# A change to a kernel

A Trainium2 kernel in Tile for eight cores. Each change is traced through the code before it is run; then its result is given, and at the end why.

## The inputs

From the reference program:

~~~python
D_MODEL = 2048
BATCH = 1
SEQ = 256
DEPTH = 2
N_A_LAYERS = DEPTH // 2
N_B_LAYERS = DEPTH - N_A_LAYERS
EPS = 1e-6
SSM_EXPAND = 2
D_INNER = SSM_EXPAND * D_MODEL
SSM_HEAD_DIM = 64
SSM_HEADS = D_INNER // SSM_HEAD_DIM
SSM_GROUPS = 8
SSM_HEADS_PER_GROUP = SSM_HEADS // SSM_GROUPS
D_STATE = 128
CONV_WIDTH = 4
SSD_CHUNK = 128
D_BC = SSM_GROUPS * D_STATE
D_XBC = D_INNER + 2 * D_BC
D_IN_PROJ = D_INNER + D_XBC + SSM_HEADS
ATT_HEAD_DIM = 128
ATT_HEADS = D_MODEL // ATT_HEAD_DIM
D_ATT = ATT_HEADS * ATT_HEAD_DIM
Q_BLOCK = 128
FFN_MULT_OF = 256
D_FF = -(-8 * D_MODEL // (3 * FFN_MULT_OF)) * FFN_MULT_OF
kernel_name = 'yoco_mamba2_fox_hybrid'
~~~

The reference program's inputs, by name, type and shape, before any split over the cores:

~~~text
x: bfloat16 [1, 256, 2048]
a_norm_w: bfloat16 [1, 2048]
a_in_proj: bfloat16 [1, 2048, 10304]
a_conv_w: bfloat16 [1, 4, 6144]
a_conv_b: bfloat16 [1, 6144]
a_dt_bias: bfloat16 [1, 64]
a_A_log: bfloat16 [1, 64]
a_D: bfloat16 [1, 64]
a_gnorm_w: bfloat16 [1, 4096]
a_out_proj: bfloat16 [1, 4096, 2048]
kv_norm_w: bfloat16 [2048]
w_kvf: bfloat16 [2048, 4112]
b_f: bfloat16 [16]
k_norm_w: bfloat16 [128]
b_norm_w: bfloat16 [1, 2048]
w_q: bfloat16 [1, 2048, 2048]
q_norm_w: bfloat16 [1, 128]
w_o: bfloat16 [1, 2048, 2048]
ffn_norm_w: bfloat16 [2, 2048]
w_gate_up: bfloat16 [2, 2048, 11264]
w_down: bfloat16 [2, 5632, 2048]
~~~

## The kernel

This version passes the check below. Parts that the changes do not touch are left out, as marked.

~~~python
import concourse.bass as bass
import concourse.tile as tile
from concourse import mybir
F32 = mybir.dt.float32
F16 = mybir.dt.float16
BF = mybir.dt.bfloat16
ACT = mybir.ActivationFunctionType
ALU = mybir.AluOpType
AX = mybir.AxisListType
G8 = [list(range(8))]
EPS = 1e-6
NSLOT = 13
# ... lines 13 to 18 stand in the diff
        "a_out_proj": (None, c, None),
        "w_down": (None, c, None),
        "w_q": (None, None, c),
        "w_o": (None, c, None),
    }
def kernel(tc, ins, outs):
    nc = tc.nc
    V, S, T, Pq, SP = nc.vector, nc.scalar, nc.tensor, nc.gpsimd, nc.sync
    from contextlib import ExitStack
    with ExitStack() as es:
        es.enter_context(tc.manual_schedule())
        pool = lambda n, b, **k: es.enter_context(tc.tile_pool(name=n, bufs=b, **k))
        cst = pool("cst", 1)
        wp = pool("wp", NSLOT)
        tmp = pool("tmp", 1)
        psb = pool("psb", 1, space=bass.MemoryType.PSUM)
        share = {}
        for h in range(2):
            for n, g in (("xt", "A"), ("snd", "A"), ("xT", "B"), ("gg", "C"), ("y", "C"), ("lgs", "C"), ("sz", "D"), ("t1_", "D"),
                         ("dec", "E"), ("jk", "E"), ("t2_", "E"), ("xa", "F"), ("act", "F"), ("xn", "G"), ("gb", "G"), ("yn", "H"), ("qk", "H"),
                         ("yT", "I"), ("pT", "I"), ("xdt", "J"), ("pn", "J"), ("gt", "L"), ("yo", "L"), ("zt", "L"), ("xk", "N"), ("u5", "N"), ("gs", "M"), ("et", "M"), ("xw", "M")):
                share[f"{n}{h}"] = f"{g}{h}"
        def tt(shape, dt, name):
            return tmp.tile(shape, dt, name=name, tag=share.get(name, name))
        bank_order = [7, 1, 3, 0, 2, 5, 4, 6]
        nbank = [0]
        def acc(dt=F32, b=None):
            if b is None:
                b = bank_order[nbank[0] % 8]
                nbank[0] += 1
            return psb.tile([128, 512], dt, name="acc", tag=f"b{b}")
        big = acc
        mm = lambda out, l, r, st, sp: T.matmul(out, lhsT=l, rhs=r, start=st, stop=sp, skip_group_check=True)
        S.preload_act_table_set("natural_log_exp_and_others")
        vec = cst.tile([16, 128], BF, name="vec")
        vecb = cst.tile([42, 128], BF, name="vecb")
        cw = cst.tile([5, 768], BF, name="cw")
# ... lines 56 to 58 left out
        S.dma_start(out=vec[:], in_=r2(ins["a_norm_w"][0, :]))
# ... lines 60 to 66 left out
        I32 = cst.tile([128, 128], F32, name="I32")
# ... lines 68 to 70 left out
        ps = nc.sync.partition_id()
# ... lines 72 to 79 left out
        for lo, n, src in ((0, 8, ins["a_dt_bias"][0:1, bass.ds(pp * 8, 8)]), (8, 8, ins["a_A_log"][0:1, bass.ds(pp * 8, 8)])):
            Pq.dma_start(out=rowv[:, lo:lo + n], in_=src)
        Pq.dma_start(out=rowv[:, 16:18], in_=ins["b_f"][bass.ds(pp * 2, 2)].unsqueeze(0))
        def late_loads():
# ... lines 84 to 94 left out
            Pq.dma_start(out=vecb[24:40, :], in_=r2(ins["b_norm_w"][0, :]))
            Pq.dma_start(out=vecb[40:41, :], in_=r2(ins["k_norm_w"][:]))
            Pq.dma_start(out=vecb[41:42, :], in_=r2(ins["q_norm_w"][0, :]))
        kp = lambda ap: ap.rearrange("(k p) c -> p k c", p=128)
        wdmas = []
        def wdma(out, in_, throttle=AHEAD):
            n = 2
            for d in out.shape:
                n *= d
            i = SP.dma_start(out=out, in_=in_).ins
            if throttle:
                left = throttle - n
                for name, m in reversed(wdmas):
                    left -= m
                    if left < 0:
                        tc.add_manual_dep(i, name, mybir.DependencyInfo(mybir.DependencyClass.Sync, mybir.DependencyReason.DATA), reason="queue depth")
                        break
            wdmas.append((i.name, n))
        def wtile():
            return wp.tile([128, WSLOT], BF, name="w", tag="w")
        def load_cols(src, col, n=256, throttle=AHEAD, parts=None):
            t = wtile()[:, 0:16 * n].rearrange("p (k c) -> p k c", k=16)
            for i in range(4):
                for lo, sz, c in (parts or ((0, n, col),)):
                    wdma(t[:, 4 * i:4 * i + 4, lo:lo + sz], kp(src[i * 512:(i + 1) * 512, bass.ds(c, sz)]), throttle)
            return [t[:, i, :] for i in range(16)]
        ip = ins["a_in_proj"][0]
        wdtt = cst.tile([128, 16, 8], BF, name="wdt")
        wfb = cst.tile([128, 16, 2], BF, name="wfb")
        wbc = load_cols(ip, 0, 256, False, ((0, 128, ps * 128 + 8192), (128, 128, ps * 128 + 9216)))
        wdma(wdtt[:], kp(ip[:, bass.ds(ps * 8 + 10240, 8)]), False)
        wxs = [load_cols(ip, ps * 512 + 4096 + i * 256, 256, False) for i in range(2)]
        wz = [load_cols(ip, ps * 512 + i * 256, 256, False) for i in range(2)]
        def load_rows(src, nfull, last, throttle=AHEAD):
            res = []
            n = nfull + (1 if last else 0)
            for g in range((n + 1) // 2):
# ... lines 132 to 148 stand in the diff
                for g in range(6):
                    n = 3 if g < 5 else 1
                    if p == 0:
                        ts.append(wtile()[:].rearrange("p (k c) -> p k c", k=3))
# ... lines 153 to 163 stand in the diff
        T.transpose(q[:, 0:16], vec[:], Ibf[0:16, 0:16])
        V.tensor_copy(anw[:], q[:, 0:16])
        def rsq(out, ss, n):
            w = out.shape[1]
            t = tt([128, 4], F32, name="rsqt")
            Pq.tensor_scalar(out=t[:, 0:w], in0=ss, scalar1=1.0 / n, scalar2=EPS, op0=ALU.mult, op1=ALU.add)
            Pq.tensor_tensor(out=out, in0=t[:, 0:w], in1=mhalf[:, 0:w], op=ALU.pow)
        def softplus_tail(x, w, nm):
            t = tt([128, 8], F32, name="sp_" + nm)
            V.scalar_tensor_tensor(out=t[:, 0:w], in0=x, scalar=-1.0, in1=x, op0=ALU.mult, op1=ALU.max)
            S.activation(t[:, 0:w], t[:, 0:w], ACT.Exp, scale=-1.0)
            S.activation(t[:, 0:w], t[:, 0:w], ACT.Ln, bias=1.0)
            return t[:, 0:w]
        def bcast_rows(rst, nm, half=None, b=None):
            q = acc(F32, b)
            mm(q[:, 0:128], rst.to_broadcast([128, 128]), I32[:], True, True)
# ... lines 180 to 183 left out
            t2 = tt([128, 128], F16, name="rh_" + nm)
            S.copy(t2[:], q[:, 0:128])
            return t, t2
        rcvA = [cst.tile([128, 8, 256], F16, name=f"rcvA{h}") for h in range(2)]
        rcvG = [cst.tile([128, 8 * 129], F32, name=f"rcvG{h}") for h in range(2)]
        r32B = [t[:].rearrange("p (r c) -> p r c", r=8) for t in rcvG]
# ... lines 190 to 196 stand in the diff
            return bk, lambda m: bk[m // 4][:, (m % 4) * 128:(m % 4 + 1) * 128]
# ... lines 198 to 205 stand in the diff
        class Send:
            def __init__(self, h, scale=1.0):
                self.h, self.scale = h, scale
                self.snd = tt([128, 16, 128], F16, name=f"snd{h}")
            def evict(self, i, bank, eng):
                d = self.snd[:, 4 * i:4 * i + 4, :].rearrange("p a b -> p (a b)")
                if eng is S:
                    S.activation(d, bank[:], ACT.Copy, scale=self.scale)
                else:
                    V.tensor_scalar(out=d, in0=bank[:], scalar1=self.scale, scalar2=None, op0=ALU.mult)
            def go(self):
                s, dst = next(semi), rcvA[self.h][:]
                inc = cc.remote_dma_broadcast_einops(dst, self.snd[:].rearrange("p (s b) c -> p s (b c)", s=8), remote_sem=s, rearrange="R p S f -> S p R f")
                cc.wait_inc(s, inc, acquire=[dst])
        def send(bk, h, scale=1.0):
            x = Send(h, scale)
            for i in range(4):
                x.evict(i, bk[i], (V, S)[i % 2])
            x.go()
        def reduce(h):
            r = rcvA[h]
            t1 = tt([128, 4, 256], F16, name=f"t1_{h}")
            t2 = tt([128, 2, 256], F32, name=f"t2_{h}")
            V.tensor_tensor(out=t1[:], in0=r[:, 0:4, :], in1=r[:, 4:8, :], op=ALU.add)
            V.tensor_tensor(out=t2[:], in0=t1[:, 0:2, :], in1=t1[:, 2:4, :], op=ALU.add)
            V.tensor_tensor(out=t2[:, 0, :], in0=t2[:, 0, :], in1=t2[:, 1, :], op=ALU.add)
            hr = hres[h][:].rearrange("p a b -> p (a b)")
            V.tensor_tensor(out=hr, in0=hr, in1=t2[:, 0, :], op=ALU.add)
        rst = [None, None]
        def reduce_pe(h):
            q = acc()
            mm(q[:, 0:256], I32[:], hres[h][:].rearrange("p a b -> p (a b)"), True, False)
            for r in range(8):
                mm(q[:, 0:256], I16[:], rcvA[h][:, r, :], False, r == 7)
            return q
        def gather(h, nw, src=None):
            pl32 = tt([128, 129], F32, name=f"pl{h}")
            pl = pl32[:].bitcast(F16)
            sq = tt([128, 2, 128], BF, name=f"sq{h}")
            sv = hres[h][:].rearrange("p a b -> p (a b)") if src is None else src[:, 0:256]
            S.activation(sq[:].rearrange("p a b -> p (a b)"), sv, ACT.Square)
            if nw is None:
                V.tensor_copy(pl[:, 0:256], sv)
            else:
                for b in range(2):
                    V.tensor_scalar(out=pl[:, 128 * b:128 * b + 128], in0=sv[:, b * 128:(b + 1) * 128], scalar1=nw[:, b:b + 1], scalar2=None, op0=ALU.mult)
            q = acc()
            for b in range(2):
                mm(q[:, 0:1], sq[:, b, :], onesb[:, 0:1], b == 0, b == 1)
            V.tensor_copy(pl32[:, 128:129], q[:, 0:1])
            s = next(semi)
            inc = cc.remote_dma_broadcast_einops(r32B[h], pl32[:], remote_sem=s, repeat="R p f -> S p R f")
            cc.wait_inc(s, inc, acquire=[r32B[h]])
            if src is not None:
                V.tensor_copy(hres[h][:].rearrange("p a b -> p (a b)"), sv)
# ... lines 261 to 266 left out
        xT, xr, xch, xrb = [], [], [], []
# ... lines 268 to 279 left out
        for h in range(2):
            t = tt([128, 16, 128], F16, name=f"xT{h}")
            for j in range(4):
                q = acc(BF, (3, 4, 5, 6, 7, 2, 0, 1)[4 * h + j])
                for i in range(4):
                    T.transpose(q[:, i * 128:(i + 1) * 128], xt[h][:, (4 * j + i) * 128:(4 * j + i + 1) * 128], Ibf[:])
                if j != 3:
                    V.tensor_tensor(out=t[:, 4 * j:4 * j + 4, :], in0=q[:].rearrange("p (a b) -> p a b", a=4),
                                    in1=anw[:, 4 * j:4 * j + 4].unsqueeze(2).to_broadcast([128, 4, 128]), op=ALU.mult)
                else:
                    for i in range(4):
                        S.activation(t[:, 4 * j + i, :], q[:, i * 128:(i + 1) * 128], ACT.Copy, scale=anw[:, 4 * j + i:4 * j + i + 1])
            xT.append(t)
        x_sq(1)
        U32 = cst.tile([128, 128], F32, name="U32")
        Pq.affine_select(U32[:], ones32[:], [[1, 128]], ALU.is_ge, 0.0, base=0, channel_multiplier=-1)
        msk = cst.tile([128, 256], F32, name="msk")
        V.memset(msk[:], 0.0)
        Pq.affine_select(msk[:, 128:256], msk[:, 128:256], [[-1, 128]], ALU.is_ge, -1e30, base=0, channel_multiplier=1)
        mneg = cst.tile([128, 4, 128], BF, name="mneg")
# ... lines 300 to 302 left out
        I16 = cst.tile([128, 128], F16, name="I16")
        V.tensor_copy(I16[:], I32[:])
        UO = cst.tile([128, 256], F16, name="UO")
# ... lines 306 to 308 left out
        Uq = cst.tile([128, 128], F16, name="Uq")
        V.tensor_scalar(out=Uq[:], in0=U32[:], scalar1=0.25, scalar2=None, op0=ALU.mult)
        onesb = cst.tile([128, 128], BF, name="onesb")
        V.memset(onesb[:], 1.0)
        mhalf = cst.tile([128, 4], F32, name="mhalf")
        V.memset(mhalf[:], -0.5)
        x_rstd(0)
# ... lines 316 to 321 stand in the diff
        V.tensor_copy(cwT[:].rearrange("p (a b) -> p a b", a=6), q[:, 0:48].rearrange("p (a b) -> p a b", a=6)[:, :, 0:5])
        dg = wtile()[:, 0:3840].rearrange("p (a b) -> p a b", a=30)
        def diag(lo, hi):
            for i in range(5 * lo, 5 * hi):
# ... lines 326 to 336 stand in the diff
        bc = cst.tile([128, 18], F32, name="bc")
        q = acc(F32, 5)
        mm(q[:, 0:18], onesb[0:1, :], rowv[:], True, True)
        V.tensor_copy(bc[:], q[:, 0:18])
        dtb, bfv = bc[:, 0:8], bc[:, 16:18]
        aneg = cst.tile([128, 8], F32, name="aneg")
        S.activation(aneg[:], bc[:, 8:16], ACT.Exp)
        V.tensor_scalar(out=aneg[:], in0=aneg[:], scalar1=-1.0, scalar2=None, op0=ALU.mult)
        dcol = cst.tile([128, 4], F32, name="dcol")
        dD = cst.tile([128, 4, 128], F16, name="dD")
        def diag_d():
            V.tensor_scalar(out=dcol[:], in0=dcb[:], scalar1=0.5, scalar2=None, op0=ALU.mult)
            for j in range(4):
                V.tensor_scalar(out=dD[:, j, :], in0=I16[:], scalar1=dcol[:, j:j + 1], scalar2=None, op0=ALU.mult)
        dr = tt([128, 2, 8], F32, name="dtr")
        for h in range(2):
            V.scalar_tensor_tensor(out=dr[:, h, :], in0=bcp[h][:, 256:264], scalar=xr[h][:], in1=dtb, op0=ALU.mult, op1=ALU.add)
            xrb.append(bcast_rows(xr[h][:], f"x{h}", None, 6 + h))
        xn = [tt([128, 6, 132], F16, name=f"xn{h}") for h in range(2)]
        def xn_evict(h, src, j0, nb):
# ... lines 357 to 361 left out
            V.tensor_tensor(out=t[:, j0:j0 + nb, 3:131], in0=src.rearrange("p (a b) -> p a b", a=nb),
                            in1=xrb[h][:].unsqueeze(1).to_broadcast([128, nb, 128]), op=ALU.mult)
        fl = lambda t: t[:].rearrange("p a b -> p (a b)")
        sp = tt([128, 16], F32, name="sp_d")
        V.scalar_tensor_tensor(out=sp[:], in0=fl(dr), scalar=-1.0, in1=fl(dr), op0=ALU.mult, op1=ALU.max)
        S.activation(sp[:], sp[:], ACT.Exp, scale=-1.0)
        S.activation(sp[:], sp[:], ACT.Ln, bias=1.0)
        xn_evict(0, bcp[0][:, 0:256], 4, 2)
        dt2 = tt([128, 2, 8], F32, name="dt")
        V.scalar_tensor_tensor(out=fl(dt2), in0=fl(dr), scalar=0.0, in1=sp[:], op0=ALU.max, op1=ALU.add)
        av = tt([128, 2, 8], F32, name="av")
        V.tensor_tensor(out=av[:], in0=dt2[:], in1=aneg[:].unsqueeze(1).to_broadcast([128, 2, 8]), op=ALU.mult)
        xn_evict(1, bcp[1][:, 0:256], 4, 2)
        ah = tt([128, 16], F16, name="ah")
        V.tensor_scalar(out=ah[:], in0=fl(av), scalar1=-60000.0, scalar2=None, op0=ALU.max)
        V.tensor_scalar(out=fl(dt2), in0=fl(dt2), scalar1=0.5, scalar2=None, op0=ALU.mult)
        V.tensor_scalar(out=xch[0][:], in0=xr[0][:], scalar1=0.5, scalar2=None, op0=ALU.mult)
        V.tensor_scalar(out=xch[1][:], in0=xr[1][:], scalar1=0.5, scalar2=None, op0=ALU.mult)
# ... lines 380 to 392 left out
        ssd = [dict(), dict()]
# ... lines 394 to 400 left out
        def decay(h, banks):
# ... lines 402 to 405 left out
            S.activation(cbm[:], o, ACT.Copy, scale=0.25)
            if h == 0:
                q = acc(F16, 4)
                T.transpose(q[:, 0:128], xa[0][:, 4, :], I16[:])
                Bt = d["Bt"] = tt([128, 128], F16, name="Bt")
                S.activation(Bt[:], q[:, 0:128], ACT.Copy, scale=0.5)
            dec = d["dec"] = tt([128, 8, 128], F16, name=f"dec{h}")
            for g in range(2):
                q = acc(F32, banks[g])
                mm(q[:], Ibf[:], mneg[:].rearrange("p a b -> p (a b)"), True, False)
                for k in range(4):
                    i = 8 * h + 4 * g + k
                    mm(q[:, k * 128:(k + 1) * 128], ah[:, i:i + 1].to_broadcast([128, 128]), U16, False, True)
# ... lines 419 to 421 left out
        def decay_mul(h):
            d = ssd[h]
            if h == 0:
                w = d["w"] = tt([128, 8], F32, name="w0")
                V.tensor_copy(w[:], d["dec"][:, :, 127])
            V.tensor_tensor(out=d["dec"][:], in0=d["dec"][:], in1=d["cbm"][:].unsqueeze(1).to_broadcast([128, 8, 128]), op=ALU.mult)
        state16 = cst.tile([128, 512], F16, name="state16")
        b8 = lambda a: a.unsqueeze(2).to_broadcast([128, a.shape[1], 64])
        v8 = lambda a, n=8: a.rearrange("p (a b) -> p a b", a=n)
        xdt = [tt([128, 8, 64], F16, name=f"xdt{h}") for h in range(2)]
        def ssd_x(hs, c, b):
            q = acc(F16, b)
            for i, h in enumerate(hs):
                for j in range(2):
                    T.transpose(q[:, i * 256 + j * 128:i * 256 + (j + 1) * 128], xa[h][:, 2 * c + j, :], I16[:])
            for i, h in enumerate(hs):
                V.tensor_tensor(out=xdt[h][:, 4 * c:4 * c + 4, :], in0=v8(q[:, i * 256:i * 256 + 256], 4), in1=b8(dt2[:, h, 4 * c:4 * c + 4]), op=ALU.mult)
        xw = tt([128, 8, 64], F16, name="xw0")
        def ssd_w():
            Pq.tensor_tensor(out=xw[:], in0=xdt[0][:], in1=b8(ssd[0]["w"][:]), op=ALU.mult)
# ... lines 442 to 448 stand in the diff
            for j in range(4):
                mm(q[:, j * 128:(j + 1) * 128], xa[h][:, j, :], dD[:, j, :], j == 0, False)
            for k in range(8):
                mm(q[:, k * 64:(k + 1) * 64], d["dec"][:, k, :], xdt[h][:, k, :], False, True)
            y = tt([128, 8, 64], F32, name=f"y{h}")
            d["y2"] = fl(y)
            if h == 1:
                q2 = acc(F32, b2)
                mm(q2[:], xa[1][:, 5, :], state16[:], True, True)
# ... lines 458 to 460 left out
        def gate_z(h, z):
            d = ssd[h]
            e = tt([128, 512], F32, name=f"zt{h}")
            S.activation(e[:], z[:], ACT.Tanh, scale=xch[h][:])
            sz = d["sz"] = tt([128, 512], F32, name=f"sz{h}")
            V.scalar_tensor_tensor(out=sz[:], in0=e[:], scalar=1.0, in1=z[:], op0=ALU.add, op1=ALU.mult)
        def gate(h):
            d = ssd[h]
            y, sz = d["y2"], d["sz"]
            V.tensor_tensor(out=y, in0=d["yp"][:] if h == 0 else y, in1=sz[:], op=ALU.mult)
            ss = tt([128, 1], F32, name=f"yss{h}")
            r = d["yr"] = tt([128, 1], F32, name=f"yr{h}")
            S.activation(sz[:], y, ACT.Square, scale=xch[h][:], accum_out=ss[:])
            rsq(r[:], ss[:], 512)
        def gate_n(h):
            d = ssd[h]
            yn = d["yn"] = tt([128, 512], F16, name=f"yn{h}")
            V.tensor_scalar(out=yn[:], in0=d["y2"], scalar1=d["yr"][:], scalar2=xch[h][:], op0=ALU.mult, op1=ALU.mult)
        def gate_t(h, b):
            q = acc(F16, b)
            for j in range(4):
                T.transpose(q[:, j * 128:(j + 1) * 128], ssd[h]["yn"][:, j * 128:(j + 1) * 128], I16[:])
            yT = ssd[h]["yT"] = tt([128, 4, 128], F16, name=f"yT{h}")
            V.tensor_tensor(out=yT[:], in0=q[:].rearrange("p (a b) -> p a b", a=4), in1=gnw.unsqueeze(2).to_broadcast([128, 4, 128]), op=ALU.mult)
        xsp = [acc(F32, 2), acc(F32, 0)]
        def xs_mm(c, ks):
            for k in ks:
                for h in range(2):
                    for j in range(2):
                        mm(xsp[c][:, h * 256 + j * 128:h * 256 + (j + 1) * 128], wxs[c][k][:, j * 128:(j + 1) * 128], xT[h][:, k, :], k == 0 and h == 0 and j == 0, k == 15)
        zp = [None, None]
        def z_mm(h, ks):
            if zp[h] is None:
                zp[h] = acc(F32, (7, 2)[h])
            for k in ks:
                for c in range(2):
                    mm(zp[h][:, c * 256:(c + 1) * 256], xT[h][:, k, :], wz[c][k], k == 0 and c == 0, k == 15)
        wo = load_rows(ins["a_out_proj"][0], 4, 0, NEAR)
# ... lines 499 to 511 left out
        xs_mm(1, range(7, 12))
        decay_mul(0)
        ssd_x((0, 1), 0, 3)
        xs_mm(1, range(12, 16))
# ... lines 516 to 536 stand in the diff
        T.transpose(q[:, 0:42], vecb[:], Ibf[0:42, 0:42])
        S.copy(prm[:], q[:, 0:42])
        gnw = prm[:, 0:4]
# ... lines 540 to 556 stand in the diff
            for b in range(2):
                T.transpose(q[:, h * 256 + b * 128:h * 256 + (b + 1) * 128], xo[h][:, b * 128:(b + 1) * 128], Ibf[:])
# ... lines 559 to 565 stand in the diff
        class Ffn:
            def __init__(self, h, wg, wd):
                self.h, self.wg, self.wd = h, wg, wd
                self.b = [None] * 4
            def blk(self, i):
                r = rcvB[self.h]
                bi, j, lo = ([(0, j, j * 128) for j in range(4)] + [(1, 0, 512), (1, 1, 640), (1, 2, 1280)]
                             + [(2 + j // 2, j % 2, 768 + j * 128) for j in range(4)])[i]
                if j == 0:
                    self.b[bi] = acc()
                out = self.b[bi][:, j * 128:(j + 1) * 128]
                for k in range(16):
                    mm(out, self.wg[k][:, lo:lo + 128], r[:, k // 2, (k % 2) * 128:(k % 2 + 1) * 128], k == 0 and j == 0, k == 15)
            def scale_a(self):
                get_rst(self.h)
            def scale_b(self):
                self.rb, self.rh = bcast_rows(rst[self.h][:], f"f{self.h}", True)
            def act_g(self):
# ... lines 584 to 588 left out
                V.tensor_tensor(out=g[:], in0=b0[:].rearrange("p (a b) -> p a b", a=4), in1=self.rb[:].unsqueeze(1).to_broadcast([128, 4, 128]), op=ALU.mult)
                S.activation(t[:], g[:], ACT.Tanh, scale=0.5)
                V.scalar_tensor_tensor(out=gs[:], in0=t[:], scalar=1.0, in1=g[:], op0=ALU.add, op1=ALU.mult)
                V.tensor_tensor(out=gs[:], in0=gs[:], in1=self.rh[:].unsqueeze(1).to_broadcast([128, 4, 128]), op=ALU.mult)
            def act_u(self, i):
                sl = slice(2 * i, 2 * i + 2)
                V.tensor_tensor(out=self.act[:, sl, :], in0=self.b[2 + i][:, 0:256].rearrange("p (a b) -> p a b", a=2), in1=self.gs[:, sl, :], op=ALU.mult)
            def act_r(self):
# ... lines 597 to 599 left out
                eb = tt([128, 2, 128], F32, name=f"eb{h}")
                u5 = tt([64, 128], F32, name=f"u5{h}")
                V.tensor_tensor(out=gb[:], in0=self.b[1][:, 0:384].rearrange("p (a b) -> p a b", a=3), in1=self.rb[:].unsqueeze(1).to_broadcast([128, 3, 128]), op=ALU.mult)
                S.activation(eb[:], gb[:, 0:2, :], ACT.Tanh, scale=0.5)
# ... lines 604 to 624 stand in the diff
            def hk(self, k):
                return rcvB[self.h][:, k // 2, (k % 2) * 128:(k % 2 + 1) * 128]
            def proj(self, w):
                b = acc()
                for k in range(16):
                    mm(b[:, 0:w[k].shape[1]], self.hk(k), w[k], k == 0, k == 15)
# ... lines 631 to 635 left out
            def v_mm(self):
                self.v = self.proj(self.wv)
            def norm(self):
                h, kf, q = self.h, self.kf, self.q
                get_rst(h)
                r = rst[h]
# ... lines 642 to 648 left out
                for i in range(4):
                    S.activation(jk[:], (kf, q)[i // 2][:, (i % 2) * 128:(i % 2 + 1) * 128], ACT.Square, scale=r[:], accum_out=ss[:, i:i + 1])
# ... lines 651 to 654 left out
                S.activation(t[:], t[:], ACT.Exp, scale=-1.0)
                S.activation(t[:], t[:], ACT.Ln, bias=1.0)
                V.tensor_scalar(out=sc[:], in0=sc[:], scalar1=r[:], scalar2=None, op0=ALU.mult)
                for i, src in ((0, kf), (2, q)):
                    V.tensor_tensor(out=qk[:, i:i + 2, :], in0=src[:, 0:256].rearrange("p (a b) -> p a b", a=2),
# ... lines 660 to 666 stand in the diff
                for i in range(4):
                    T.transpose(q[:, i * 128:(i + 1) * 128], self.qk[:, i, :], I16[:])
                self.qT = tt([128, 2, 128], F16, name=f"qT{h}")
                q4 = q[:].rearrange("p (a b) -> p a b", a=4)
                V.tensor_scalar(out=kT[:, :, h * 128:(h + 1) * 128], in0=q4[:, 0:2, :], scalar1=knw, scalar2=None, op0=ALU.mult)
                V.tensor_scalar(out=self.qT[:], in0=q4[:, 2:4, :], scalar1=qnw, scalar2=128 ** -0.5, op0=ALU.mult, op1=ALU.mult)
            def logits(self):
                h = self.h
                n = self.n = 128 * (h + 1)
                lg = acc()
                for d in range(2):
                    mm(lg[:, d * 256:d * 256 + n], self.qT[:, d, :], kT[:, d, 0:n], d == 0, False)
                    if h == 1:
                        mm(lg[:, d * 256:d * 256 + 256], nh[0][:, d:d + 1].to_broadcast([128, 128]), UO[:], False, False)
                    mm(lg[:, d * 256 + n - 128:d * 256 + n], nh[h][:, d:d + 1].to_broadcast([128, 128]), U16, False, True)
                lgs = tt([128, 2, 256], F32, name=f"lgs{h}")
                mx = tt([128, 2], F32, name=f"mx{h}")
                lg3 = lg[:].rearrange("p (a b) -> p a b", a=2)
                mk = msk[:, 256 - n:256]
                V.tensor_tensor(out=lgs[:, :, 0:n], in0=lg3[:, :, 0:n], in1=mk.unsqueeze(1).to_broadcast([128, 2, n]), op=ALU.add)
                V.tensor_reduce(out=mx[:], in_=lgs[:, :, 0:n], axis=AX.X, op=ALU.max, negate=True)
                rsum = tt([128, 2], F32, name=f"rsum{h}")
                pn = self.pn = tt([128, 2, 256], F16, name=f"pn{h}")
                for d in range(2):
                    S.activation(lgs[:, d, 0:n], lgs[:, d, 0:n], ACT.Exp, bias=mx[:, d:d + 1], accum_out=rsum[:, d:d + 1])
                V.reciprocal(rsum[:], rsum[:])
                V.tensor_tensor(out=pn[:, :, 0:n], in0=lgs[:, :, 0:n], in1=rsum[:].unsqueeze(2).to_broadcast([128, 2, n]), op=ALU.mult)
            def tr_p(self):
                q = acc(F16)
                pT = self.pT = tt([128, 4, 128], F16, name=f"pT{self.h}")
                nb = self.h + 1
                for d in range(2):
                    for j in range(nb):
                        i = d * nb + j
                        T.transpose(q[:, i * 128:(i + 1) * 128], self.pn[:, d, j * 128:(j + 1) * 128], I16[:])
                V.tensor_copy(pT[:, 0:2 * nb, :].rearrange("p a b -> p (a b)"), q[:, 0:2 * nb * 128])
            def pv(self):
                nb = self.h + 1
                q = acc()
                for d in range(2):
                    for j in range(nb):
                        mm(q[:, d * 128:(d + 1) * 128], vt[j][:, d * 128:(d + 1) * 128], self.pT[:, d * nb + j, :], j == 0, j == nb - 1)
                self.oT = tt([128, 2, 128], F16, name=f"oT{self.h}")
                S.copy(self.oT[:].rearrange("p a b -> p (a b)"), q[:, 0:256])
            def out(self):
                self.bk = partials_mm(self.wo, [self.oT[:, d, :] for d in range(2)])
        vt = [cst.tile([128, 256], F16, name=f"vt{h}") for h in range(2)]
        kT = cst.tile([128, 2, 256], F16, name="kT")
        nh = [cst.tile([128, 2], F16, name=f"nh{h}") for h in range(2)]
        wkt = wtile()[:].rearrange("p (k c) -> p k c", k=16)
        for i in range(4):
            wdma(wkt[:, 4 * i:4 * i + 4, 0:256], kp(ins["w_kvf"][i * 512:(i + 1) * 512, bass.ds(ps * 256, 256)]))
        wk = [wkt[:, k, 0:256] for k in range(16)]
        SP.dma_start(out=wfb[:], in_=kp(ins["w_kvf"][:, bass.ds(ps * 2 + 4096, 2)]))
        wq = load_rows_k(ins["w_q"][0])
        wv = load_cols(ins["w_kvf"], ps * 256 + 2048)
        wao = load_rows(ins["w_o"][0], 2, 0)
        f16 = lambda w: [t.bitcast(F16) for t in w]
        def scaled(w, nw, ks, eng):
            for k in ks:
                if eng is S:
                    S.activation(w[k].bitcast(F16), w[k], ACT.Copy, scale=nw[:, k:k + 1])
                else:
                    V.tensor_scalar(out=w[k].bitcast(F16), in0=w[k], scalar1=nw[:, k:k + 1], scalar2=None, op0=ALU.mult)
        F = Ffn(0, wg, wd)
        F.blk(0)
        F.scale_a()
        reduce(1)
        F.blk(1)
        F.blk(2)
        F.scale_b()
        F.blk(3)
        gather(1, fnw0)
        F.blk(4)
        F.act_g()
# ... lines 742 to 758 stand in the diff
        x.go()
        scaled(wq, bnw, range(16), V)
        scaled(wv, kvw, range(8), S)
# ... lines 762 to 832 stand in the diff
        F.act_u(1)
        x = Send(0, 0.5)
# ... lines 835 to 863 stand in the diff
        G.blk(7)
        G.blk(8)
        G.act_u(0)
        G.blk(9)
# ... lines 868 to 899 stand in the diff
~~~

## The check

Each version is built for the chip and then run in the instruction-level simulator with its race detector on. The run must end, and the outputs must be finite and agree with the reference within bounds. A version can fail by a data race, a semaphore race, a deadlock, NaN or inf, wrong values, a read of memory that it has not written, or a refusal by the build. The simulator fills memory that was never written with NaN and refuses most reads of bytes that still belong to an earlier tile. Tile gives a tile its slot at its first write; tiles of one tag take their slots in the order in which the code first writes them, while other ready work may be reordered; a deadlock over slots is found when the kernel is built.

## Change 1, to the kernel above

~~~diff
--- before.py
+++ after.py
@@ -13,6 +13,8 @@
 WSLOT = 4224
 AHEAD = 1750000
 NEAR = 800000
+CLOSE = 600000
+TIGHT = 400000
 def input_shard_spec():
     c = ("core_a", "core_b", "hbm")
     return {
@@ -132,17 +134,21 @@
                 t = wtile()[:, 0:4096].rearrange("p (k c) -> p k c", k=2)
                 for i in range(min(2, n - 2 * g)):
                     k = 2 * g + i
-                    p = 128 if k < nfull else last
                     for j in range(2):
-                        wdma(t[0:p, i, j * 1024:(j + 1) * 1024], src[k * 128:k * 128 + p, j * 1024:(j + 1) * 1024], throttle)
-                    res.append(t[0:p, i, :])
+                        c = slice(j * 1024, (j + 1) * 1024)
+                        if k < nfull:
+                            wdma(t[:, i, c], src[k * 128:k * 128 + 128, c], throttle)
+                        else:
+                            wdma(t[0:last, i, c], src[k * 128:k * 128 + last, c], throttle)
+                            wdma(t[last:128, i, c], src[k * 128 + last - 128:k * 128, c], throttle)
+                    res.append(t[:, i, :])
             return res
         def load_rows_k(src):
             t = wtile()[:, 0:4096].rearrange("p (k c) -> p k c", k=16)
             for i in range(4):
                 wdma(t[:, 4 * i:4 * i + 4, :], kp(src[i * 512:(i + 1) * 512, :]))
             return [t[:, i, :] for i in range(16)]
-        def load_gu(l):
+        def load_gu(l, near):
             w = ins["w_gate_up"][l]
             ts = []
             for p, parts in enumerate((((0, 704, 0), (704, 64, 5632 + 640)), ((768, 640, 5632),))):
@@ -153,11 +159,11 @@
                     rows = slice(g * 384, g * 384 + n * 128)
                     for lo, sz, off in parts:
                         if sz == 64:
-                            wdma(ts[g][:, 0:n, lo:lo + sz], kp(w[rows, bass.ds(ps * 704 + off, sz)]), NEAR)
+                            wdma(ts[g][:, 0:n, lo:lo + sz], kp(w[rows, bass.ds(ps * 704 + off, sz)]), near[p])
                         else:
                             for i in range(n):
                                 k = g * 3 + i
-                                wdma(ts[g][:, i, lo:lo + sz], w[k * 128:k * 128 + 128, bass.ds(ps * 704 + off, sz)], NEAR)
+                                wdma(ts[g][:, i, lo:lo + sz], w[k * 128:k * 128 + 128, bass.ds(ps * 704 + off, sz)], near[p])
             return [ts[k // 3][:, k % 3, :] for k in range(16)]
         anw = cst.tile([128, 16], F32, name="anw")
         q = acc(BF, 2)
@@ -190,7 +196,7 @@
         v16 = lambda n, dt: [t[:, 0:8 * n].bitcast(dt).rearrange("p (r c) -> p r c", r=8) for t in rcvG]
         rcvB, rcvD = v16(129, F16), v16(128, BF)
         hres = [cst.tile([128, 2, 128], F32, name=f"hres{h}") for h in range(2)]
-        cc = es.enter_context(tc.collective(replica_groups=G8, shared_outs=[t[:] for t in rcvA + rcvG], sems=18))
+        cc = es.enter_context(tc.collective(replica_groups=G8, shared_outs=[t[:] for t in rcvA + rcvG], sems=19))
         semi = iter(cc.sems)
         def new_banks(bs=(None,) * 4):
             bk = [acc(F32, b) for b in bs]
@@ -198,8 +204,8 @@
         def partials_mm(w, rhs, bs=(None,) * 4, mid=None):
             bk, o = new_banks(bs)
             for m in range(16):
-                if m == 12 and mid:
-                    mid()
+                if mid and m == mid[0]:
+                    mid[1]()
                 for k in range(len(w)):
                     mm(o(m), w[k][:, m * 128:(m + 1) * 128], rhs[k], k == 0, k == len(w) - 1)
             return bk
@@ -316,6 +322,13 @@
         x_rstd(1)
         late_loads()
         cwT = cst.tile([128, 30], F32, name="cwT")
+        bcp = [acc(F32, 3), acc(F32, 4)]
+        def bc_mm(ks):
+            for k in ks:
+                for h in range(2):
+                    for j in range(2):
+                        mm(bcp[h][:, j * 128:(j + 1) * 128], wbc[k][:, j * 128:(j + 1) * 128], xT[h][:, k, :], k == 0 and j == 0, k == 15)
+        bc_mm(range(8))
         q = acc(BF, 5)
         for b in range(6):
             T.transpose(q[:, b * 8:b * 8 + 5], cw[:, b * 128:(b + 1) * 128], Ibf[0:5, 0:5])
@@ -326,11 +339,7 @@
                 V.tensor_scalar(out=dg[:, i, :], in0=Ibf[:], scalar1=cwT[:, i:i + 1], scalar2=None, op0=ALU.mult)
         diag(4, 6)
         diag(0, 1)
-        bcp = [acc(F32, 3), acc(F32, 4)]
-        for k in range(16):
-            for h in range(2):
-                for j in range(2):
-                    mm(bcp[h][:, j * 128:(j + 1) * 128], wbc[k][:, j * 128:(j + 1) * 128], xT[h][:, k, :], k == 0 and j == 0, k == 15)
+        bc_mm(range(8, 16))
         for h in range(2):
             for k in range(16):
                 mm(bcp[h][:, 256:264], xT[h][:, k, :], wdtt[:, k, :], False, k == 15)
@@ -442,7 +451,7 @@
         def ssd_state():
             q = acc(F32, 4)
             mm(q[:], ssd[0]["Bt"][:], fl(xw), True, True)
-            S.activation(state16[:], q[:], ACT.Copy, scale=0.5)
+            V.tensor_scalar(out=state16[:], in0=q[:], scalar1=0.5, scalar2=None, op0=ALU.mult)
         def ssd_y(h, b, b2=None):
             d = ssd[h]
             q = d["yp"] = acc(F32, b)
@@ -516,21 +525,22 @@
         for h in range(2):
             xn_evict(h, xsp[1][:, h * 256:(h + 1) * 256], 2, 2)
         diag_d()
-        wg = load_gu(0)
+        wg = load_gu(0, (NEAR, TIGHT))
         z_mm(0, range(0, 4))
         conv(0, 2, 2)
         z_mm(0, range(4, 6))
         conv(1, 2, 2)
         decay(1, (4, 1))
         z_mm(0, range(6, 8))
-        ssd_x((0,), 1, 3)
+        ssd_x((0, 1), 1, 3)
         ssd_w()
         z_mm(0, range(8, 11))
         ssd_y(0, 0)
-        z_mm(0, range(11, 16))
-        ssd_x((1,), 1, 3)
+        decay_mul(1)
+        z_mm(0, range(11, 14))
+        ssd_state()
+        z_mm(0, range(14, 16))
         gate_z(0, zp[0])
-        decay_mul(1)
         gate(0)
         prm = cst.tile([128, 42], F32, name="prm")
         q = acc(BF, 5)
@@ -540,17 +550,14 @@
         knw, qnw = prm[:, 40:41], prm[:, 41:42]
         fnw0, fnw1, kvw, bnw = prm[:, 4:6], prm[:, 6:8], prm[:, 8:24], prm[:, 24:40]
         z_mm(1, range(0, 4))
-        ssd_state()
-        z_mm(1, range(4, 8))
         ssd_y(1, 1, 6)
         gate_n(0)
-        z_mm(1, range(8, 16))
+        z_mm(1, range(4, 16))
         gate_t(0, 4)
         gate_z(1, zp[1])
         gate(1)
-        bk = partials_mm(wo, [ssd[0]["yT"][:, k, :] for k in range(4)], (7, 3, 0, 5))
         gate_n(1)
-        gate_t(1, 6)
+        bk = partials_mm(wo, [ssd[0]["yT"][:, k, :] for k in range(4)], (7, 3, 0, 5), (14, lambda: gate_t(1, 6)))
         send(bk, 0)
         q = acc(BF, 1)
         for h in range(2):
@@ -559,7 +566,7 @@
         for h in range(2):
             S.copy(hres[h][:], q[:, h * 256:(h + 1) * 256].rearrange("p (a b) -> p a b", a=2))
         rq = [None]
-        bk = partials_mm(wo, [ssd[1]["yT"][:, k, :] for k in range(4)], (2, 4, 6, 1), lambda: rq.__setitem__(0, reduce_pe(0)))
+        bk = partials_mm(wo, [ssd[1]["yT"][:, k, :] for k in range(4)], (2, 4, 6, 1), (12, lambda: rq.__setitem__(0, reduce_pe(0))))
         gather(0, fnw0, rq[0])
         send(bk, 1)
         wd = load_rows(ins["w_down"][0], 5, 64, NEAR)
@@ -604,21 +611,14 @@
                 V.tensor_copy(u5[:], gb[64:128, 1, :])
                 V.scalar_tensor_tensor(out=eb[:], in0=eb[:], scalar=1.0, in1=gb[:, 0:2, :], op0=ALU.add, op1=ALU.mult)
                 V.tensor_tensor(out=act[:, 4, :], in0=eb[:, 0, :], in1=gb[:, 2, :], op=ALU.mult)
+                V.memset(act[64:128, 5, :], 0.0)
                 V.tensor_tensor(out=act[0:64, 5, :], in0=eb[0:64, 1, :], in1=u5[:], op=ALU.mult)
-            def down_start(self):
-                self.bk, self.o = new_banks()
             def down_bank(self, j):
                 b = acc()
                 for i, k in enumerate((4, 5, 0, 1, 2, 3)):
-                    p = 128 if k < 5 else 64
                     for m in range(4 * j, 4 * j + 4):
-                        mm(b[:, (m % 4) * 128:(m % 4 + 1) * 128], self.wd[k][:, m * 128:(m + 1) * 128], self.act[0:p, k, :], i == 0 and m % 4 == 0, i == 5)
+                        mm(b[:, (m % 4) * 128:(m % 4 + 1) * 128], self.wd[k][:, m * 128:(m + 1) * 128], self.act[:, k, :], i == 0 and m % 4 == 0, i == 5)
                 return b
-            def down_cols(self, b, ms):
-                for m in ms:
-                    for k in (4, 5, 0, 1, 2, 3):
-                        p = 128 if k < 5 else 64
-                        mm(self.o(8 * b + m), self.wd[k][:, (2 * m + b) * 128:(2 * m + b + 1) * 128], self.act[0:p, k, :], k == 4 and m % 4 == 0, k == 3)
         class Attn:
             def __init__(self, h, wk, wq, wv, wo):
                 self.h, self.wk, self.wq, self.wv, self.wo = h, wk, wq, wv, wo
@@ -660,7 +660,8 @@
                                     in1=sc[:, i:i + 2].unsqueeze(2).to_broadcast([128, 2, 128]), op=ALU.mult)
                 V.tensor_tensor(out=f[:], in0=f[:], in1=t[:], op=ALU.add)
                 V.tensor_scalar(out=nh[h][:], in0=f[:], scalar1=60000.0, scalar2=None, op0=ALU.min)
-                S.activation(vt[h][:], self.v[:, 0:256], ACT.Copy, scale=r[:])
+            def ev_v(self):
+                S.activation(vt[self.h][:], self.v[:, 0:256], ACT.Copy, scale=rst[self.h][:])
             def tr_qk(self):
                 h = self.h
                 q = acc(F16)
@@ -742,17 +743,18 @@
         F.blk(5)
         F.blk(6)
         F.act_r()
+        G = Ffn(1, wg, wd)
+        G.scale_a()
         F.blk(7)
         F.blk(8)
         F.act_u(0)
         F.blk(9)
         F.blk(10)
         F.act_u(1)
-        G = Ffn(1, wg, wd)
-        G.scale_a()
         G.blk(0)
         G.scale_b()
         scaled(wk, kvw, range(16), V)
+        V.tensor_tensor(out=wkt[:, :, 256:258].bitcast(F16), in0=wfb[:], in1=kvw.unsqueeze(2).to_broadcast([128, 16, 2]), op=ALU.mult)
         x = Send(0, 0.5)
         for j in range(4):
             x.evict(j, F.down_bank(j), (V, S)[j % 2])
@@ -762,71 +764,71 @@
         G.blk(1)
         G.blk(2)
         reduce(0)
-        G.blk(3)
-        G.blk(4)
-        G.blk(5)
+        for i in range(3, 7):
+            G.blk(i)
         gather(0, None)
         G.act_g()
-        G.blk(6)
         G.act_r()
         G.blk(7)
-        V.tensor_tensor(out=wkt[:, :, 256:258].bitcast(F16), in0=wfb[:], in1=kvw.unsqueeze(2).to_broadcast([128, 16, 2]), op=ALU.mult)
-        scaled(wv, kvw, range(8, 16), V)
         G.blk(8)
         G.act_u(0)
+        scaled(wv, kvw, range(8, 16), V)
         wk, wq, wv = [wkt[:, k, 0:258].bitcast(F16) for k in range(16)], f16(wq), f16(wv)
+        G.blk(9)
+        G.blk(10)
+        G.act_u(1)
+        wg1 = load_gu(1, (CLOSE, CLOSE))
+        wd1 = load_rows(ins["w_down"][1], 5, 64, NEAR)
         A = Attn(0, wk, wq, wv, wao)
         A.k_mm()
         A.q_mm()
+        A.norm()
+        x = Send(1, 0.5)
+        b = [G.down_bank(j) for j in (0, 1)]
+        A.tr_qk()
+        x.evict(0, b[0], S)
+        x.evict(1, b[1], V)
+        b = G.down_bank(2)
+        A.logits()
+        x.evict(2, b, S)
+        b = G.down_bank(3)
+        x.evict(3, b, S)
+        x.go()
         A.v_mm()
-        A.norm()
-        G.blk(9)
-        G.blk(10)
-        G.act_u(1)
-        wg1 = load_gu(1)
-        wd1 = load_rows(ins["w_down"][1], 5, 64, NEAR)
-        A.tr_qk()
-        x = Send(1, 0.5)
-        b = [G.down_bank(0)]
-        A.logits()
-        x.evict(0, b[0], S)
-        b = [G.down_bank(j) for j in (1, 2)]
+        A.ev_v()
         A.tr_p()
-        x.evict(1, b[0], V)
-        x.evict(2, b[1], S)
-        b = G.down_bank(3)
         A.pv()
-        x.evict(3, b, V)
-        x.go()
         A.out()
         send(A.bk, 0)
         gather(1, None, reduce_pe(1))
-        gather(0, fnw1, reduce_pe(0))
+        rq = reduce_pe(0)
         B = Attn(1, wk, wq, wv, wao)
         B.k_mm()
+        gather(0, fnw1, rq)
         B.q_mm()
+        B.norm()
         B.v_mm()
-        B.norm()
+        B.ev_v()
         F = Ffn(0, wg1, wd1)
+        F.scale_a()
         F.blk(0)
-        F.scale_a()
         F.blk(1)
+        B.tr_qk()
+        F.blk(2)
+        B.logits()
+        F.blk(3)
         F.scale_b()
-        F.blk(2)
-        B.tr_qk()
-        F.blk(3)
-        B.logits()
         F.blk(4)
         F.blk(5)
+        B.tr_p()
+        F.blk(6)
+        B.pv()
         F.act_g()
-        F.blk(6)
-        B.tr_p()
         F.blk(7)
-        B.pv()
+        B.out()
+        send(B.bk, 1)
         F.act_r()
         F.blk(8)
-        B.out()
-        send(B.bk, 1)
         F.act_u(0)
         F.blk(9)
         F.blk(10)
@@ -835,29 +837,37 @@
         for j in range(2):
             x.evict(j, F.down_bank(j), (V, S)[j % 2])
         reduce(1)
+        x.evict(2, F.down_bank(2), S)
         gather(1, fnw1)
-        for j in range(2, 4):
-            x.evict(j, F.down_bank(j), (V, S)[j % 2])
+        x.evict(3, F.down_bank(3), V)
         x.go()
+        raw = tt([128, 256], F16, name="raw")
+        V.tensor_copy(raw[:], hres[1][:].rearrange("p a b -> p (a b)"))
+        s = next(semi)
+        rR = rcvG[0][:, 0:1024].bitcast(F16)
+        inc = cc.remote_dma_broadcast_einops(rR.rearrange("p (r c) -> p r c", r=8), raw[:], remote_sem=s, repeat="R p f -> S p R f")
+        cc.wait_inc(s, inc, acquire=[rR])
         G = Ffn(1, wg1, wd1)
         G.scale_a()
         G.blk(0)
+        G.blk(1)
         G.scale_b()
-        for i in range(1, 4):
-            G.blk(i)
+        resB = tt([128, 2, 128], F16, name="resB")
+        pv = nc.vector.partition_id()
+        for b in range(2):
+            V.tensor_copy(resB[:, b, :], rR[:, bass.ds(pv * 128 + b * 1024, 128)])
+        G.blk(2)
+        G.blk(3)
+        reduce(0)
         G.act_g()
         for i in range(4, 7):
             G.blk(i)
         G.act_r()
-        def total_t(h, b, r0, po):
-            q = acc()
-            mm(q[:, 0:128], hres[h][:, b, :], I32[:], True, False)
-            for r in range(8):
-                mm(q[:, 0:128], r0[:, r, :], I16[:], False, r == 7)
-            V.tensor_copy(po, q[:, 0:128])
         poA = tt([128, 256], BF, name="poA")
+        q = acc()
         for b in range(2):
-            total_t(0, b, rcvA[0][:, :, b * 128:(b + 1) * 128], poA[:, b * 128:(b + 1) * 128])
+            mm(q[:, b * 128:(b + 1) * 128], hres[0][:, b, :], I32[:], b == 0, True)
+        V.tensor_copy(poA[:], q[:, 0:256])
         s = next(semi)
         inc = cc.remote_dma_broadcast_einops(rcvD[0], poA[:], remote_sem=s, repeat="R p f -> S p R f")
         cc.wait_inc(s, inc, acquire=[rcvD[0]])
@@ -868,32 +878,34 @@
         G.blk(10)
         G.act_u(1)
         SP.dma_start(out=outs[0][0, 0:128, :], in_=rcvD[0].rearrange("p r c -> p (r c)"))
-        G.down_start()
-        sndB = tt([128, 2, 8, 128], F16, name="snd1")
+        snd = tt([128, 2, 8, 128], F16, name="snd1")
         rA = rcvA[1][:].rearrange("p r c -> p (r c)").rearrange("p (b r c) -> p b r c", b=2, r=8)
         rD = rcvD[1].rearrange("p r c -> p (r c)").rearrange("p (b r c) -> p b r c", b=2, r=8)
-        o4 = outs[0][0, 128:256, :].rearrange("t (r b c) -> t b r c", r=8, b=2)
-        def send_half(b):
-            for i in range(2):
-                d = sndB[:, b, 4 * i:4 * i + 4, :].rearrange("p a b -> p (a b)")
-                if i:
-                    S.activation(d, G.bk[2 * b + i][:], ACT.Copy, scale=0.5)
-                else:
-                    V.tensor_scalar(out=d, in0=G.bk[2 * b + i][:], scalar1=0.5, scalar2=None, op0=ALU.mult)
+        o4 = outs[0][0, 128:256, :].rearrange("t (b r c) -> t b r c", r=8, b=2)
+        def send_half(b, bk, split):
+            d = snd[:, b].rearrange("p a b -> p (a b)")
+            n = 256 if split else 512
+            V.tensor_scalar(out=d[:, 0:512], in0=bk[0][:], scalar1=0.5, scalar2=None, op0=ALU.mult)
+            if split:
+                V.tensor_scalar(out=d[:, 512:768], in0=bk[1][:, 0:256], scalar1=0.5, scalar2=None, op0=ALU.mult)
+            S.activation(d[:, 1024 - n:1024], bk[1][:, 512 - n:512], ACT.Copy, scale=0.5)
             s = next(semi)
-            inc = cc.remote_dma_broadcast_einops(rA[:, b], sndB[:, b], remote_sem=s, rearrange="R p S f -> S p R f")
+            inc = cc.remote_dma_broadcast_einops(rA[:, b], snd[:, b], remote_sem=s, rearrange="R p S f -> S p R f")
             cc.wait_inc(s, inc, acquire=[rA[:, b]])
         def fin_half(b):
             po = tt([128, 128], BF, name=f"poB{b}")
-            total_t(1, b, rA[:, b], po[:])
+            q = acc()
+            mm(q[:, 0:128], resB[:, b, :], I16[:], True, False)
+            for r in range(8):
+                mm(q[:, 0:128], rA[:, b, r, :], I16[:], False, r == 7)
+            V.tensor_copy(po[:], q[:, 0:128])
             s = next(semi)
             inc = cc.remote_dma_broadcast_einops(rD[:, b], po[:], remote_sem=s, repeat="R p f -> S p R f")
             cc.wait_inc(s, inc, acquire=[rD[:, b]])
             SP.dma_start(out=o4[:, b], in_=rD[:, b])
-        G.down_cols(0, range(8))
-        send_half(0)
-        G.down_cols(1, range(4))
+        bk = [G.down_bank(j) for j in range(2)]
+        send_half(0, bk, False)
+        bk = [G.down_bank(j) for j in range(2, 4)]
+        send_half(1, bk, True)
         fin_half(0)
-        G.down_cols(1, range(4, 8))
-        send_half(1)
         fin_half(1)
~~~

### Trace

1. Hunks in order.
 - `CLOSE` and `TIGHT` are added as throttles.
 - `load_rows` pads the short row block to 128 partitions; `load_gu` takes a throttle pair.
 - `sems=19`. `mid` becomes a pair (m, function).
 - `bcp` (banks 3, 4) opens before the `cwT` transposes (bank 5), split 8 + 8.
 - `ssd_state` evicts on V and moves up with `decay_mul(1)`; one `ssd_x((0, 1), 1, 3)` replaces two calls; `gate_t(1, 6)` runs inside `partials_mm`.
 - `act[64:128, 5, :]` is zeroed and `down_bank` contracts over 128. `ev_v` leaves `norm`.
 - The FFN/attention interleave is reordered, moving the rotating banks.
 - The tail adds `raw`, `rR` (on `rcvG[0]`) and `resB`, and permutes the output columns of the second token half.

2. Padding. D_FF is 22*256 = 5632, so 704 rows per core = 5*128 + 64. For k = 5 the real rows 640..703 go to partitions 0..63, and `src[k * 128 + last - 128:k * 128, c]` is rows 576..639, 64 rows, to partitions 64..127. Could the padding add anything? Those bytes are finite weights, and `V.memset(act[64:128, 5, :], 0.0)` makes their factor zero before any `down_bank`. For `wo` and `wao`, `k < nfull` always holds. The throttle loop only picks an earlier entry of `wdmas`, so smaller limits cannot form a cycle.

3. `bcp` early. Banks 3 and 4 last held the `xT[0]` transposes, evicted before. The k = 0, j = 0 matmul clears each bank once, and the transposes in between write bank 5 only. Per the Trainium skill's PSUM page, clearing covers just the written bank, so the partial sums survive to `bc_mm(range(8, 16))` and the later `bcp[h][:, 256:264]`.

4. SSD part. Does `ssd_x((0, 1), 1, 3)` read `xa[1]` blocks 2, 3 too soon? `conv(1, 2, 2)` is issued before it. It fills 2*256 = 512 F16 columns, one tile. `ssd_state` uses bank 4 after `decay(1, (4, 1))`, whose reads lie in lines left out but belong to that call; `xw` comes from `ssd_w` on Pq, issued earlier. `state16` is a legal V output from PSUM to SBUF, read later by `ssd_y(1, 1, 6)`. `gate_t(0, 4)` takes bank 4 after that read.

5. `mid` at m = 14. The partials sit in 7, 3, 0, 5; `gate_t(1, 6)` uses bank 6, last held by `q2`. Its input comes from `gate_n(1)`, now before. The next partials use 2, 4, 6, 1; the V read of bank 6 is issued before `send(bk, 0)`.

6. Rotating banks: could a tile's last read now come after eight more `acc()` calls? `reduce_pe(0)` and the first gather's `q` are the first two rotating draws, so they take 7 and 1, and the next is 3; bank 1 still holds the last of the second partials, so that `q` waits for its S read in `send(bk, 1)`, which does not depend on `q`. Assuming the unseen helpers draw none:
 - F: b0 3, scale_b 0, gather 2, b1 5, b2 4, b3 6. G: b0 7, scale_b 1. Down banks 3, 0, 2, 5. G b1 4, gather 6, b2 7 (b0 already read by `act_g`), b3 1.
 - A: kf 3, q 0; down 2, 5; tr_qk 4; down 6; lg 7; down 1; v 3 (kf read in `norm`); tr_p 0; pv 2; out 5, 4, 6, 7.
 - `reduce_pe(1)` 1, gather 3, rq 0, B.kf 2, gather 5, B.q 4, B.v 6, F.b0 7, tr_qk 1, lg 3, scale_b 0, F.b1 2, tr_p 5, pv 4, F.b2 6, B.out 7, 1, 3, 0.

7. The tight spot is `B.out()` taking bank 7 while F.b0 held it. `F.act_g()` stands two calls earlier, so the read precedes it. F.b3 then takes 2 after `F.act_r()`. Down 5, 4, 6, gather 7, down 1; G.b0 3, scale_b 0, b1 2, poA 5, b2 4, b3 6; down 7, 1, 3, 0; final 2, 5. Every predecessor but the one under the first gather's `q` is read earlier in program order.

8. `ev_v`. `rst[self.h]` is read after `norm`; between `A.norm()` and `A.ev_v()` no `get_rst` is called, and `F.scale_a()` follows `B.ev_v()`. `vt` is written before `pv`. `G.scale_a()` moved up needs only `gather(1, fnw0)`, already sent. The second half of `scaled(wv, ...)` still precedes the `f16(wv)` rebinding. `wfb` is loaded before its multiply into columns 256:258 of rows 264 wide.

9. Weight slots. At `wg1`, the live tiles are `wd` 3, `wkt`, `wq`, `wv`, `wao` = 7, plus 6 = 13. `wd1` waits for `G.down_bank(3)`; only SP waits, and the matmuls up to there use weights already queued. No cycle.

10. Semaphores. Draws in order: send 0, gather 0, send 1, gather 1, F go, gather 0, G go, A send, gather 1, gather 0, B send, F go, gather 1 (13), `raw` 14, `poA` 15, two `send_half` 17, two `fin_half` 19. This equals `sems=19`; none is reused.

11. Tail indices. Core r receives blocks m = 8b + r, features b*1024 + r*128 + p. Their residual owner is 4b + r//2, sub-block r%2; in `rR` that is (4b + r//2)*256 + (r%2)*128 = b*1024 + r*128, which is `pv * 128 + b * 1024`. The maximum end is 896 + 1024 + 128 = 2048, the width of `rR`. `"t (b r c) -> t b r c"` matches. `fin_half` transposes `resB` and the eight partials with `I16`. F16 rounding is far below the BF16 output's.

12. Is the `raw` write safe over `rcvB[0]` on a peer? `raw` depends on `reduce(1)`, and a peer's B send precedes its `F.blk(9)`, so data flow alone does not order it. The collective has ready signals for which peers wait, on a declared `shared_outs` buffer; the local F reads are issued before the broadcast. The same protocol covers `poA` over `rR` after the `resB` copies, issued earlier on V.

13. `send_half(1, bk, True)`: V reads `bk[1][:, 0:256]` and S reads `bk[1][:, 256:512]`, one bank. The PSUM page makes two simultaneous readers a collision. Tile's bank tracker serializes two engines on one bank of one tensor, so the pair is ordered. Pieces 512:768 and 768:1024 complete `snd`. For `poA`, b = 1 has start False after b = 0 cleared the bank, so it overwrites, then accumulates its own passes.

14. `snd`, `gs`, `jk`, `lgs` and `t2_` tags separate by half; the interleaved attention and FFN are always of opposite halves, so no tag order inverts. `raw` and `resB` add 1 KiB; the total cannot be formed.

15. Nothing found leads to a failure. The riskiest new access is the broadcast into `rcvG[0]`, closed by `cc.wait_inc(s, inc, acquire=[rR])` with the collective's ready signals. The run-time offset on V is second. The forecast is a pass.

Verdict before the run: it passes the check (chance of passing: 82 in 100).

### Result

The version failed with a data race.

~~~text
concourse.bass_interp.WorkerRaceCondition: Worker process crashed during simulation: 2 (exit code 1), 3 (exit code 1), 4 (exit code 1), 5 (exit code 1), 7 (exit code 1), 8 (exit code 1)
Worker 2 raised bass_rust.RaceCondition: Multi-core race on rcvG0_176: prior op issued by core 1, current op issued by core 3 (detected on core 1)
WRITE(rcvG0_176) without proper synchronization with prior op READ(rcvG0_176) which is core 1 PE instruction #3050, but this WRITE is only synchronized with core 1 PE instructions through #2974.
Prior Instruction I-2547 :  PE Matmult out=[dt.float32@acc_2525_set+128:[[512, 128], [1, 128]]] in=[dt.float16@rcvG0_176_set+644:[[2064, 128], [1, 128]], dt.bfloat16@w_1819_set+3968:[[4224, 128], [1, 128]]] start_tensor_calc=False stop_tensor_calc=False tile_size=(128, 128) tile_position=(0, 0) ldweights=False  layer=timed_kernel
Current Instruction I-2685 :  PL RemoteDMABroadcastHostgenTriggerAnt wait:S[DVE_88]>=255 out=[dt.float16@rcvG0_176_set:[[2064, 128], [1, 2048]]] in=[dt.float16@raw_2683_set:[[256, 128], [1, 256]]] contiguous_bytes=512 remote_sem=114 remote_sem_name=collective_13_88 local_sem_update=SyncUpdate(sync_type='semaphore', id=142, ant_name='DMAHOSTGEN2_88', update_mode='sem-add-imm', update_value=16, update_reg=None) src_stride_d=0 src_stride_i=262144 src_stride_j=0 dst_stride_s=512 dst_stride_i=262144 dst_stride_j=0 dim_i=128 dim_j=1 dst_shared=False cce=0 cce_dtype=0 replica_group_size=8 port_peer_o [cut]
Prior Instruction Traceback:
File "kernel.py", line 834, in kernel
F.blk(10)
File "kernel.py", line 585, in blk
mm(out, self.wg[k][:, lo:lo + 128], r[:, k // 2, (k % 2) * 128:(k % 2 + 1) * 128], k == 0 and j == 0, k == 15)
File "kernel.py", line 53, in <lambda>
mm = lambda out, l, r, st, sp: T.matmul(out, lhsT=l, rhs=r, start=st, stop=sp, skip_group_check=True)
~~~

## Trying a fix

Core 3's `raw` broadcast (I-2685) writes core 1's `rcvG0_176`, which core 1's `F.blk(10)` (PE #3050) reads. The write is ordered only after core 1's PE #2974. `raw` follows `reduce(1)`, so it knows the peers' B sends, which precede `F.blk(9)`. Declared `shared_outs` and `wait_inc` do not hold core 3's `raw` back for core 1's F reads, contrary to step 12. The next arrival from a peer that covers those reads is the F send, consumed by `reduce(0)`, so `raw` belongs after it. The added `rR` use has the same slip again: `poA` overwrites `rR` through `rcvD[0]`, and no message says that a peer has copied `resB`. Sending `poA` into `rcvA[0]`, after the `resB` copies, cures that: they wait for every peer's `raw`, issued after its `reduce(0)` last read `rcvA[0]`.

~~~diff
--- before.py
+++ after.py
@@ -842,4 +842,12 @@
         x.evict(3, F.down_bank(3), V)
         x.go()
+        G = Ffn(1, wg1, wd1)
+        G.scale_a()
+        G.blk(0)
+        G.blk(1)
+        G.scale_b()
+        G.blk(2)
+        G.blk(3)
+        reduce(0)
         raw = tt([128, 256], F16, name="raw")
         V.tensor_copy(raw[:], hres[1][:].rearrange("p a b -> p (a b)"))
@@ -848,20 +856,12 @@
         inc = cc.remote_dma_broadcast_einops(rR.rearrange("p (r c) -> p r c", r=8), raw[:], remote_sem=s, repeat="R p f -> S p R f")
         cc.wait_inc(s, inc, acquire=[rR])
-        G = Ffn(1, wg1, wd1)
-        G.scale_a()
-        G.blk(0)
-        G.blk(1)
-        G.scale_b()
+        G.act_g()
+        for i in range(4, 7):
+            G.blk(i)
+        G.act_r()
         resB = tt([128, 2, 128], F16, name="resB")
         pv = nc.vector.partition_id()
         for b in range(2):
             V.tensor_copy(resB[:, b, :], rR[:, bass.ds(pv * 128 + b * 1024, 128)])
-        G.blk(2)
-        G.blk(3)
-        reduce(0)
-        G.act_g()
-        for i in range(4, 7):
-            G.blk(i)
-        G.act_r()
         poA = tt([128, 256], BF, name="poA")
         q = acc()
@@ -870,6 +870,7 @@
         V.tensor_copy(poA[:], q[:, 0:256])
         s = next(semi)
-        inc = cc.remote_dma_broadcast_einops(rcvD[0], poA[:], remote_sem=s, repeat="R p f -> S p R f")
-        cc.wait_inc(s, inc, acquire=[rcvD[0]])
+        rP = rcvA[0][:].bitcast(BF)
+        inc = cc.remote_dma_broadcast_einops(rP, poA[:], remote_sem=s, repeat="R p f -> S p R f")
+        cc.wait_inc(s, inc, acquire=[rP])
         G.blk(7)
         G.blk(8)
@@ -878,5 +879,5 @@
         G.blk(10)
         G.act_u(1)
-        SP.dma_start(out=outs[0][0, 0:128, :], in_=rcvD[0].rearrange("p r c -> p (r c)"))
+        SP.dma_start(out=outs[0][0, 0:128, :], in_=rP.rearrange("p r c -> p (r c)"))
         snd = tt([128, 2, 8, 128], F16, name="snd1")
         rA = rcvA[1][:].rearrange("p r c -> p (r c)").rearrange("p (b r c) -> p b r c", b=2, r=8)
~~~

V runs `reduce(0)`, the `raw` copy, the `resB` copies and the `poA` copy in that order. The first puts `raw` after every peer's F reads; the `resB` wait puts `poA` after every peer's `reduce(0)`. The 19 semaphores, the bank rotation and the space total stay the same. V may wait for peers' `raw`, which needs only their `reduce(0)`, so no cycle forms. The remaining risks are the BF view of `rcvA[0]` and a tail fault that the stop at `raw` hid. Chance of passing: 86 in 100.

The patched version passed the check.

The pass confirms that both overwrites are ordered in the simulator; the patched version was not run on a chip. The patch cures the fault. It gives up `raw` in flight under `G.blk(0)` to `G.blk(3)`. Moving `poA` was not tested alone. The try's "The next arrival from a peer that covers those reads is the F send" is false: `gather(1, fnw1)` stands before `x.go()`, and its PE sum follows `F.blk(10)`.

## Why change 1 failed

The rule, which the message shows: a push needs an ordering with each receiver's earlier reads of the same bytes. Before the change, the printed next push into `rcvG[0]` was `poA`, made after token half 0's partials in `rcvA[0]`. Those need every peer's `x.go()`, which depends on its whole F.

DVE order puts core 3's own `x.evict(3, F.down_bank(3), V)` before `raw`, so an overwrite needs core 3 about four down banks ahead of core 1. No printed line or message shows such a lead, and none rules it out. The missing order is a real hazard between cores, though no run on a chip shows the overwrite.

The trace in hindsight. Step 12 went wrong. It reached the right pair, noted that "data flow alone does not order it", and then closed it with "The collective has ready signals for which peers wait". No printed line gives such a signal for `rcvG[0]` after the F reads. "The local F reads are issued before the broadcast" holds for the sender's own reads, not for a peer's. Placing `reduce(1)` against `F.blk(10)` on two cores shows the gap. Step 15 repeats the false closure: `cc.wait_inc(s, inc, acquire=[rR])` makes this core's later uses of `rR` wait for the arrivals, and does not hold back the `raw` push for a peer's reads.

Step 12's claim that `poA` over `rR` is safe "after the `resB` copies" is also false across cores. `reduce(0)` needs a peer's `x.go()`, which precedes that peer's `resB` copies, so a second race was likely (not run). The patched version lacks it, because `poA` goes to `rcvA[0]`.

The semaphore count in step 10 holds: the `raw` send is index 13, matching `collective_13` in the message. Its order is wrong in one place, without effect on the count: the last `gather(1, fnw1)` draws before F's second `x.go()`.

To carry over. When a change adds a push into a receive buffer used earlier, take the last read of those bytes on each receiver and require that the push waits, directly or through other cores, for something that is ordered after that read; a local `acquire` does not order a peer's write.
